# A change to a kernel

A Trainium2 kernel in Tile for eight cores. Each change is traced through the code before it is run; then its result is given, and at the end why.

## The inputs

From the reference program:

~~~python
D_MODEL = 2048
BATCH = 1
SEQ = 512
DEPTH = 1
CHUNK = 64
D_MIX = D_MODEL
SB_HEADS = 8
SB_HEAD_DIM = 128
SB_WIDTH = SB_HEADS * SB_HEAD_DIM
SB_BLOCK = 128
SG_GROUPS = 8
SG_WIDTH = D_MIX - SB_WIDTH
SG_GROUP_DIM = SG_WIDTH // SG_GROUPS
SG_BLOCK = 128
IN_WIDTH = 3 * SB_WIDTH + 2 * SG_WIDTH
PEER_HEADS = 8
PEER_N_KEYS = 128
PEER_N_EXPERTS = PEER_N_KEYS * PEER_N_KEYS
PEER_KEY_DIM = 128
PEER_TOPK = 16
PEER_TOKEN_BLOCK = 128
RMS_EPS = 1e-6
kernel_name = 'hybrid_stickbreak_gmlp_peer'
_drawn_inputs = setup_float32
def setup_float32(seed: int = 0) -> dict:
    key = jax.random.key(0)
    ks = jax.random.split(key, 16)
    f32 = jnp.float32
    nrm = lambda k, shape, scale: jax.random.normal(k, shape, f32) * scale
    gain = lambda k, shape: 1.0 + 0.02 * jax.random.normal(k, shape, f32)
    return {
        'x': jax.random.normal(ks[0], (BATCH, SEQ, D_MODEL), f32),
        'norm_mix': gain(ks[1], (DEPTH, D_MODEL)),
        'w_in': nrm(ks[2], (DEPTH, D_MODEL, IN_WIDTH), D_MODEL ** -0.5),
        'q_norm': gain(ks[3], (DEPTH, SB_HEAD_DIM)),
        'k_norm': gain(ks[4], (DEPTH, SB_HEAD_DIM)),
        'sg_norm': gain(ks[5], (DEPTH, SG_GROUPS, SG_GROUP_DIM)),
        'sg_w': nrm(ks[6], (DEPTH, SG_GROUPS, SG_BLOCK, SG_BLOCK), SG_BLOCK ** -0.5),
        'sg_b': 1.0 + 0.1 * jax.random.normal(ks[7], (DEPTH, SG_GROUPS, SG_BLOCK), f32),
        'out_norm_sb': gain(ks[8], (DEPTH, SB_WIDTH)),
        'out_norm_sg': gain(ks[9], (DEPTH, SG_WIDTH)),
        'w_out': nrm(ks[10], (DEPTH, D_MIX, D_MODEL), D_MIX ** -0.5),
        'norm_ffn': gain(ks[11], (DEPTH, D_MODEL)),
        'peer_w_query': nrm(ks[12], (DEPTH, D_MODEL, PEER_HEADS * 2 * PEER_KEY_DIM), D_MODEL ** -0.5),
        'peer_sub_keys': nrm(ks[13], (DEPTH, 2, PEER_N_KEYS, PEER_KEY_DIM), PEER_KEY_DIM ** -0.5),
        'peer_u': nrm(ks[14], (DEPTH, PEER_N_EXPERTS, D_MODEL), D_MODEL ** -0.5),
        'peer_v': nrm(ks[15], (DEPTH, PEER_N_EXPERTS, D_MODEL), PEER_HEADS ** -0.5),
    }
def setup_float32(seed=0):
    import zlib
    import numpy as np
    out = dict(_drawn_inputs(seed))
    spreads = {}
    factors = {'q_norm': 5.451,
     'k_norm': 5.368,
     'sg_norm': 4.2,
     'out_norm_sb': 3.449,
     'out_norm_sg': 3.451,
     'norm_ffn': 3.034}
    for name, (base, spread) in spreads.items():
        noise = np.random.default_rng([zlib.crc32(name.encode()), seed]).standard_normal(out[name].shape)
        drawn = base * np.exp(spread * noise) if base else spread * noise
        out[name] = __import__('jax').numpy.asarray(drawn.astype(out[name].dtype))
    for name, factor in factors.items():
        out[name] = (out[name] * factor).astype(out[name].dtype)
    return out
def setup_inputs():
    return {k: jnp.asarray(v).astype(jnp.bfloat16) for k, v in setup_float32(0).items()}
~~~

## The kernel

This version passes the check below. Parts that the changes do not touch are left out, as marked.

~~~python
from contextlib import ExitStack
import concourse.bass as bass
from concourse import mybir
from concourse.masks import make_identity
BF = mybir.dt.bfloat16
F32 = mybir.dt.float32
U32 = mybir.dt.uint32
AF = mybir.ActivationFunctionType
ALU = mybir.AluOpType
AX = mybir.AxisListType
GROUPS = [list(range(8))]
EPS = 1e-6
NEG = -3.0e38
KB = 1024
ET = mybir.EngineType
def input_shard_spec():
    s = ("core_a", "core_b", "hbm")
    return {
        "w_out": (None, None, s),
        "peer_w_query": (None, None, s),
        "peer_u": (None, s, None),
        "peer_v": (None, s, None),
        "sg_w": (None, s, None, None),
        "sg_b": (None, s, None),
        "sg_norm": (None, s, None),
        "out_norm_sb": (None, s),
        "out_norm_sg": (None, s),
        "norm_ffn": (None, s),
    }
def kernel(tc, ins, outs):
    nc = tc.nc
    out = outs[0]
    with ExitStack() as es:
        const = es.enter_context(tc.sbuf_pool(name="const", bufs=1))
        uvp = es.enter_context(tc.sbuf_pool(name="uvp", bufs=20))
        ph = es.enter_context(tc.sbuf_pool(name="ph", bufs=1))
        small = es.enter_context(tc.sbuf_pool(name="small", bufs=1))
        psb = es.enter_context(tc.psum_pool(name="psb", bufs=5))
        pst = es.enter_context(tc.psum_pool(name="pst", bufs=1))
        psu = es.enter_context(tc.psum_pool(name="psu", bufs=2))
        es.enter_context(tc.manual_schedule(engines={ET.PE, ET.DVE, ET.Activation}))
        def big(name):
            return psb.tile([128, 512], F32, name=name, tag="big")
        def tpb(name):
            return pst.tile([128, 1024], BF, name=name, tag="tp")
        def tpf(name):
            return pst.tile([128, 512], F32, name=name, tag="tp")
        def utp(name):
            return psu.tile([128, 1024], BF, name=name, tag="utp")
        def sm(shape, name, dt=F32):
            return small.tile(shape, dt, name=name, tag=name)
        pid = nc.sync.partition_id()
        xt = []
        for t in range(4):
            x_t = ph.tile([128, 2048], BF, name=f"x{t}", offset=t * 4 * KB)
            nc.sync.dma_start(out=x_t[:], in_=ins["x"][0, t * 128:(t + 1) * 128, :])
            xt.append(x_t)
        prow = const.tile([16, 128], BF, name="prow")
        prowq = const.tile([2, 128], BF, name="prowq")
        prows = const.tile([3, 128], BF, name="prows")
# ... lines 61 to 63 left out
        for c in range(4):
            w_c = ph.tile([128, 4, 640], BF, name=f"win{c}", offset=40 * KB + c * 5 * KB)
            win.append(w_c)
        def load_w(cols):
            for c in range(4):
                for s in cols:
                    src = wn[0, c * 512:(c + 1) * 512, bass.ds(pid * 128 + s * 1024, 128)]
                    nc.sync.dma_start(out=win[c][:, :, s * 128:(s + 1) * 128],
                                      in_=src.rearrange("(k p) c -> p k c", p=128))
        load_w((0,))
        nc.sync.dma_start(out=prowq[0:1, :], in_=ins["q_norm"][:, :])
        nc.sync.dma_start(out=prowq[1:2, :], in_=ins["k_norm"][:, :])
        load_w((1, 4, 3, 2))
        nc.sync.dma_start(out=prows[0:1, :], in_=ins["sg_norm"][0, :, :])
        nc.sync.dma_start(out=prows[1:2, :], in_=ins["out_norm_sb"][:, :])
        nc.sync.dma_start(out=prows[2:3, :], in_=ins["out_norm_sg"][:, :])
        nfrow = const.tile([1, 256], BF, name="nfrow")
        nc.sync.dma_start(out=nfrow[:], in_=ins["norm_ffn"][:, :])
        sgb = const.tile([1, 128], BF, name="sgb")
        nc.sync.dma_start(out=sgb[:], in_=ins["sg_b"][0, :, :])
        sgw = const.tile([128, 128], BF, name="sgw")
        nc.sync.dma_start(out=sgw[:], in_=ins["sg_w"][0, 0, :, :])
        skey = const.tile([128, 2, 128], BF, name="skey")
        nc.sync.dma_start(out=skey[:], in_=ins["peer_sub_keys"][0].rearrange("s n k -> n s k"))
        x_own = const.tile([128, 4, 256], BF, name="x_own")
        nc.sync.dma_start(out=x_own[:], in_=ins["x"][0, :, bass.ds(pid * 256, 256)].rearrange("(t p) c -> p t c", p=128))
        def load_u(g):
            us = uvp.tile([128, 2048], BF, name="us", tag="uv")
            nc.sync.dma_start(out=us[:], in_=ins["peer_u"][0, g * 128:(g + 1) * 128, :])
            return us
        zsel = const.tile([128, 15], F32, name="zsel")
        nc.vector.memset(zsel[:], 0.0)
        nc.vector.memset(zsel[:, 7:8], 1.0)
        omask = const.tile([128, 8], F32, name="omask")
        nc.sync.dma_start(out=omask[:], in_=zsel[:, bass.ds(pid, 8)])
        ident = const.tile([128, 128], BF, name="ident")
        make_identity(nc, ident[:])
        identf = const.tile([128, 128], F32, name="identf")
        make_identity(nc, identf[:])
        ones = const.tile([128, 128], BF, name="ones")
        nc.gpsimd.memset(ones[:], 1.0)
        onesf = const.tile([128, 128], F32, name="onesf")
        nc.gpsimd.memset(onesf[:], 1.0)
        negones = const.tile([128, 128], BF, name="negones")
        nc.gpsimd.memset(negones[:], -1.0)
        negtri = const.tile([128, 128], BF, name="negtri")
        nc.gpsimd.affine_select(out=negtri[:], in_=negones[:], pattern=[[-1, 128]], compare_op=ALU.is_ge,
                                fill=0.0, base=0, channel_multiplier=1)
        strict = const.tile([128, 128], F32, name="strict")
        nc.gpsimd.affine_select(out=strict[:], in_=onesf[:], pattern=[[1, 128]], compare_op=ALU.is_gt,
                                fill=0.0, base=0, channel_multiplier=-1)
        zeros = const.tile([128, 128], BF, name="zeros")
        nc.gpsimd.memset(zeros[:], 0.0)
        maskneg = const.tile([128, 128], BF, name="maskneg")
        nc.gpsimd.affine_select(out=maskneg[:], in_=zeros[:], pattern=[[1, 128]], compare_op=ALU.is_gt,
                                fill=-30000.0, base=0, channel_multiplier=-1)
        eps = const.tile([128, 1], F32, name="eps")
        nc.gpsimd.memset(eps[:], EPS)
        iota = const.tile([128, 128, 16], BF, name="iota")
        nc.gpsimd.iota(iota[:], pattern=[[1, 128], [0, 16]], base=0, channel_multiplier=0,
                       allow_small_or_imprecise_dtypes=True)
        iota16 = const.tile([128, 16, 64], BF, name="iota16")
        nc.gpsimd.iota(iota16[:], pattern=[[1, 16], [0, 64]], base=0, channel_multiplier=0,
                       allow_small_or_imprecise_dtypes=True)
        nc.scalar.preload_act_table_set("natural_log_exp_and_others")
        def rstd_act(dst, src, scale):
            nc.scalar.activation(dst, src, AF.Ln, scale=scale, bias=eps[:, 0:1])
            nc.scalar.activation(dst, dst, AF.Exp, scale=-0.5)
        def hilo(pay, src, o=512, n=4):
            nc.vector.tensor_copy(pay[:, o:o + n], src)
            nc.vector.tensor_tensor(out=pay[:, o + n:o + 2 * n], in0=src, in1=pay[:, o:o + n], op=ALU.subtract)
        def sumhilo(dst, allv, o=512, n=4):
            v = allv[:, :, o:o + 2 * n].rearrange("p r (h t) -> p t h r", h=2)
            nc.vector.tensor_reduce(out=dst, in_=v, axis=AX.XY, op=ALU.add)
        gp = tpb("gp")
        nc.tensor.transpose(gp[:, 0:16], prow[0:16, :], ident[0:16, 0:16])
        gmix = const.tile([128, 16], F32, name="gmix")
        nc.vector.tensor_copy(gmix[:], gp[:, 0:16])
        ssx = sm([128, 8], "ssx")
        rsx = sm([128, 4], "rsx")
        junk = ph.tile([128, 1024], BF, name="junk", offset=20 * KB)
        junk2 = ph.tile([128, 1024], BF, name="junk2", offset=22 * KB)
        def xsq(t):
            nc.scalar.activation(junk[:], xt[t][:, 0:1024], AF.Square, accum_out=ssx[:, t:t + 1])
            nc.vector.scalar_tensor_tensor(out=junk2[:], in0=xt[t][:, 1024:2048], scalar=1.0,
                                           in1=xt[t][:, 1024:2048], op0=ALU.mult, op1=ALU.mult,
                                           accum_out=ssx[:, 4 + t:5 + t])
        hT = ph.tile([128, 16, 512], BF, name="hT", offset=24 * KB)
        xsq(0)
        for pr in range(2):
            for k4 in range(4):
                tp = psb.tile([128, 1024], BF, name=f"xT{pr}{k4}", tag="big") if k4 % 2 else utp(f"xT{pr}{k4}")
                for h in range(2):
                    for k in range(4):
                        kt = k4 * 4 + k
                        nc.tensor.transpose(tp[:, k * 256 + h * 128:k * 256 + h * 128 + 128],
                                            xt[2 * pr + h][:, kt * 128:(kt + 1) * 128], ident[:])
                for k in range(4):
                    kt = k4 * 4 + k
                    dst = hT[:, kt, pr * 256:(pr + 1) * 256]
                    if kt % 16 in (0, 2, 4, 5, 7, 9, 11, 13, 15):
                        nc.vector.tensor_scalar(out=dst, in0=tp[:, k * 256:(k + 1) * 256],
                                                scalar1=gmix[:, kt:kt + 1], scalar2=None, op0=ALU.mult)
                    else:
                        nc.scalar.activation(dst, tp[:, k * 256:(k + 1) * 256], AF.Copy, scale=gmix[:, kt:kt + 1])
            if pr == 0:
                xsq(1)
        xsq(2)
        xsq(3)
        nc.vector.tensor_tensor(out=rsx[:], in0=ssx[:, 0:4], in1=ssx[:, 4:8], op=ALU.add)
        rstd_act(rsx[:], rsx[:], 1.0 / 2048)
        def bcast_rows(dst, col, n, pool, name):
            p = tpf(name + "P")
            for t in range(n):
                dg = pool(f"{name}dg{t}")
                nc.vector.tensor_scalar(out=dg[:], in0=identf[:], scalar1=col[:, t:t + 1], scalar2=None, op0=ALU.mult)
                nc.tensor.matmul(p[:, t * 128:(t + 1) * 128], onesf[:], dg[:], start=True, stop=True)
            nc.vector.tensor_copy(dst, p[:, 0:n * 128])
        ut = []
        ust = [load_u(g) for g in range(16)]
        fills = [0, None]
        def fill(n, act_share=(1, 3)):
            for _ in range(n):
                i = fills[0]
                if i >= 32:
                    return
                g, hf = i // 2, i % 2
                if hf == 0:
                    ut.append(uvp.tile([128, 16, 128], BF, name="ut", tag="uv"))
                tp = utp(f"ut{g}{hf}")
                for k in range(8):
                    kt = hf * 8 + k
                    nc.tensor.transpose(tp[:, k * 128:(k + 1) * 128], ust[g][:, kt * 128:(kt + 1) * 128], ident[:])
                dst = ut[g][:, hf * 8:(hf + 1) * 8, :].rearrange("p k e -> p (k e)")
                if i % 5 in act_share:
                    nc.scalar.copy(dst, tp[:])
                else:
                    nc.vector.tensor_copy(dst, tp[:])
                fills[0] += 1
        def wcol(kt, s, n=1):
            return win[kt // 4][:, kt % 4, s * 128:(s + n) * 128]
        with tc.sbuf_pool(name="att", bufs=1) as att:
            def projT(s_, name):
                p = big(name)
                for kt in range(16):
                    nc.tensor.matmul(p[:], wcol(kt, s_), hT[:, kt, :], start=kt == 0, stop=kt == 15)
                return p
            def projt(s_, name, ts=(0, 1, 2, 3), p=None):
                p = p or big(name)
                for t in ts:
                    for kt in range(16):
                        nc.tensor.matmul(p[:, t * 128:(t + 1) * 128], hT[:, kt, t * 128:(t + 1) * 128], wcol(kt, s_),
                                         start=kt == 0, stop=kt == 15)
                return p
            qP = projT(0, "qP")
            gpq = utp("gpq")
            nc.tensor.transpose(gpq[:, 0:2], prowq[0:2, :], ident[0:2, 0:2])
            gqk = const.tile([128, 2], F32, name="gqk")
            nc.vector.tensor_copy(gqk[:], gpq[:, 0:2])
            nc.vector.tensor_scalar(out=gqk[:, 0:1], in0=gqk[:, 0:1], scalar1=128.0 ** -0.5, scalar2=None, op0=ALU.mult)
            rbx = ph.tile([128, 512], F32, name="rbx", offset=17 * KB)
            bcast_rows(rbx[:], rsx, 4, lambda nm: att.tile([128, 128], F32, name=nm, tag="dgx", bufs=2), "rbx")
            kP = projT(1, "kP")
            def qk1(src, name):
                qx = ph.tile([128, 512], F32, name=name + "x", offset=12 * KB)
                nc.vector.tensor_tensor(out=qx[:], in0=src[:], in1=rbx[:], op=ALU.mult)
                sq = att.tile([128, 512], BF, name=name + "sq")
                nc.scalar.activation(sq[:], qx[:], AF.Square)
                ms = tpf(name + "ms")
                nc.tensor.matmul(ms[:], ones[:], sq[:], start=True, stop=True)
                return qx, ms
            def qk2(qx, ms, gain, name):
                rs = att.tile([128, 512], F32, name="qkrs", bufs=2)
                rstd_act(rs[:], ms[:], 1.0 / 128)
                dst = att.tile([128, 512], F32, name=name + "n")
                nc.vector.scalar_tensor_tensor(out=dst[:], in0=qx[:], scalar=gain, in1=rs[:],
                                               op0=ALU.mult, op1=ALU.mult)
                return dst
            qx, qms = qk1(qP, "q")
            kx = ph.tile([128, 512], F32, name="kx", offset=14 * KB)
            nc.vector.tensor_tensor(out=kx[:], in0=kP[:], in1=rbx[:], op=ALU.mult)
            qn = qk2(qx, qms, gqk[:, 0:1], "q")
            ksq = att.tile([128, 512], BF, name="ksq")
# ... lines 247 to 254 left out
            z2 = psu.tile([128, 512], F32, name="z2", tag="utp")
# ... lines 256 to 272 left out
            def nabs(i):
                z_, n, _ = grp[i]
                ab[i] = ph.tile([128, n], F32, name=f"ab{i}", offset=i * 2 * KB)
                nc.scalar.activation(ab[i][:], z_[:, 0:n], AF.Abs)
                nc.scalar.activation(ab[i][:], ab[i][:], AF.Exp, scale=-1.0)
                nc.scalar.activation(ab[i][:], ab[i][:], AF.Ln, bias=1.0)
            def spl_(i):
                z_, n, diag = grp[i]
                f = ph.tile([128, n], F32, name=f"sp{i}", offset=6 * KB + i * 2 * KB)
                nc.vector.scalar_tensor_tensor(out=f[:], in0=z_[:, 0:n], scalar=0.0, in1=ab[i][:],
                                               op0=ALU.max, op1=ALU.add)
                for a, b in diag:
                    nc.vector.tensor_tensor(out=f[:, a:b], in0=f[:, a:b], in1=strict[:], op=ALU.mult)
                sph[i] = att.tile([128, n], BF, name=f"sph{i}")
                spl[i] = att.tile([128, n], BF, name=f"spl{i}")
                nc.vector.tensor_copy(sph[i][:], f[:])
                nc.vector.tensor_tensor(out=spl[i][:], in0=f[:], in1=sph[i][:], op=ALU.subtract)
            nabs(0)
            nabs(1)
            spl_(0)
            nabs(2)
            spl_(1)
            spl_(2)
            hv = [[sph[1][:, 0:512], spl[1][:, 0:512]], [sph[0][:, 0:384], spl[0][:, 0:384]],
                  [sph[2][:, 0:256], spl[2][:, 0:256]], [sph[0][:, 384:512], spl[0][:, 384:512]]]
            gains = const.tile([128, 3], F32, name="gains")
            nc.vector.tensor_copy(gains[:], gp2[:, 0:3])
            sgwT = const.tile([128, 128], BF, name="sgwT")
            nc.vector.tensor_copy(sgwT[:], gp2[:, 128:256])
            nc.vector.memset(sgwT[64:128, 0:64], 0.0)
            skT = const.tile([128, 2, 128], F32, name="skT")
# ... lines 304 to 306 left out
            nc.tensor.matmul(bBp[:, 128:384], ones[0:1, :], nfrow[0:1, :], start=True, stop=True)
            bB = const.tile([128, 384], F32, name="bB")
            nc.vector.tensor_copy(bB[:], bBp[:, 0:384])
            us_ = ph.tile([128, 512], F32, name="us_", offset=20 * KB)
            nc.vector.tensor_tensor(out=us_[:], in0=uP[:], in1=rbx[:], op=ALU.mult)
            vg = att.tile([128, 512], F32, name="vg")
            for t in range(4):
                nc.scalar.activation(vg[:, t * 128:(t + 1) * 128], gP[:, t * 128:(t + 1) * 128], AF.Gelu,
                                     scale=rsx[:, t:t + 1])
            uT = att.tile([128, 512], BF, name="uT")
            nc.scalar.activation(uT[:], us_[:], AF.Gelu)
            ssv = sm([128, 4], "ssv")
            vsq = ph.tile([128, 512], F32, name="vsq", offset=22 * KB)
            nc.vector.tensor_tensor(out=vsq[:], in0=vg[:], in1=vg[:], op=ALU.mult)
            nc.vector.tensor_reduce(out=ssv[:], in_=vsq[:].rearrange("p (t c) -> p t c", t=4), axis=AX.X, op=ALU.add)
            rsv = sm([128, 4], "rsv")
            rstd_act(rsv[:], ssv[:], 1.0 / 128)
            wj = [None] * 4
            for j in (3, 2, 1, 0):
                n = 512 - 128 * j
# ... lines 327 to 334 left out
                wj[j] = att.tile([128, n], BF, name=f"w{j}")
                nc.scalar.activation(wj[j][:], z_[:, 0:n], AF.Exp)
            vb = att.tile([128, 4, 128], BF, name="vb")
            nc.vector.tensor_tensor(out=vb[:], in0=vg[:].rearrange("p (t c) -> p t c", t=4),
                                    in1=rsv[:].unsqueeze(2).to_broadcast([128, 4, 128]), op=ALU.mult)
            mP = big("mP")
            for t in range(4):
                nc.tensor.matmul(mP[:, t * 128:(t + 1) * 128], vb[:, t, :], sgwT[:], start=True, stop=True)
            vv = att.tile([128, 512], BF, name="vv")
# ... lines 344 to 349 left out
            ysg = att.tile([128, 512], F32, name="ysg")
            nc.vector.scalar_tensor_tensor(out=ysg[:].rearrange("p (t c) -> p t c", t=4),
                                           in0=mP[:].rearrange("p (t c) -> p t c", t=4), scalar=gains[:, 0:1],
                                           in1=bB[:, 0:128].unsqueeze(1).to_broadcast([128, 4, 128]),
                                           op0=ALU.mult, op1=ALU.add)
            nc.vector.tensor_tensor(out=ysg[:], in0=ysg[:], in1=uT[:], op=ALU.mult)
            def send_y(src, gain, name):
                pay = att.tile([128, 520], BF, name=name + "pay")
                sq = att.tile([128, 512], BF, name=name + "ysq")
                nc.scalar.activation(sq[:], src, AF.Square)
                nc.vector.tensor_scalar(out=pay[:, 0:512], in0=src, scalar1=gain, scalar2=None, op0=ALU.mult)
                sp = tpf(name + "ss")
                for t in range(4):
                    nc.tensor.matmul(sp[:, t:t + 1], sq[:, t * 128:(t + 1) * 128], ones[:, 0:1], start=True, stop=True)
                hilo(pay, sp[:, 0:4])
                return pay
            pay_sg = send_y(ysg[:], gains[:, 2:3], "sg")
            pay_sb = send_y(yP[:], gains[:, 1:2], "sb")
            ysg_all = ph.tile([128, 8, 520], BF, name="sgall", offset=60 * KB)
            ysb_all = ph.tile([128, 8, 520], BF, name="sball", offset=69 * KB)
            with tc.collective(replica_groups=GROUPS, shared_outs=[ysg_all[:], ysb_all[:]], sems=2) as cc:
                i0 = cc.remote_dma_broadcast_einops(ysg_all[:], pay_sg[:], remote_sem=cc.sems[0], repeat="R p f -> S p R f")
                i1 = cc.remote_dma_broadcast_einops(ysb_all[:], pay_sb[:], remote_sem=cc.sems[1], repeat="R p f -> S p R f")
                cc.wait_inc(cc.sems[0], i0, acquire=[ysg_all[:]])
                cc.wait_inc(cc.sems[1], i1, acquire=[ysb_all[:]])
            fill(8)
            wo = ph.tile([128, 16, 256], BF, name="wo", offset=40 * KB)
            nc.sync.dma_start(out=wo[:], in_=ins["w_out"][0].rearrange("(k p) c -> p k c", p=128))
            wq = ph.tile([128, 16, 256], BF, name="wq", offset=48 * KB)
            nc.sync.dma_start(out=wq[:], in_=ins["peer_w_query"][0].rearrange("(k p) c -> p k c", p=128))
            def ystat(allv, name):
                rs = sm([128, 4], name)
                sumhilo(rs[:], allv)
                rstd_act(rs[:], rs[:], 1.0 / 1024)
                return rs
            rs_sg = ystat(ysg_all, "rssg")
            xP = []
            x1t = ph.tile([128, 4, 256], F32, name="x1t", offset=24 * KB)
            for t in range(4):
                p = big(f"xP{t}")
                xP.append(p)
                for r in range(8):
                    nc.tensor.matmul(p[:, 0:256], ysg_all[:, r, t * 128:(t + 1) * 128], wo[:, 8 + r, :],
                                     start=r == 0, stop=r == 7)
                nc.vector.scalar_tensor_tensor(out=x1t[:, t, :], in0=p[:, 0:256], scalar=rs_sg[:, t:t + 1],
                                               in1=x_own[:, t, :], op0=ALU.mult, op1=ALU.add)
            fill(3)
            rs_sb = ystat(ysb_all, "rssb")
            x1 = const.tile([128, 4, 256], BF, name="x1")
            ss2 = sm([128, 4], "ss2")
            xgs = [None] * 4
            def x1_mm(t):
                p = xP[t]
                for r in range(8):
                    nc.tensor.matmul(p[:, 256:512], ysb_all[:, r, t * 128:(t + 1) * 128], wo[:, r, :],
                                     start=r == 0, stop=r == 7)
            def x1_el(t):
                x1f = ph.tile([128, 256], F32, name=f"x1f{t}", offset=28 * KB + t * KB)
                nc.vector.scalar_tensor_tensor(out=x1f[:], in0=xP[t][:, 256:512], scalar=rs_sb[:, t:t + 1],
                                               in1=x1t[:, t, :], op0=ALU.mult, op1=ALU.add)
                xg = ph.tile([128, 256], BF, name=f"xg{t}", offset=32 * KB + t * 512)
                nc.vector.tensor_tensor(out=xg[:], in0=x1f[:], in1=bB[:, 128:384], op=ALU.mult)
                xgs[t] = xg
                jk = ph.tile([128, 256], BF, name=f"jk{t}", offset=34 * KB + t * 512)
                nc.scalar.activation(jk[:], x1f[:], AF.Square, accum_out=ss2[:, t:t + 1])
                nc.scalar.copy(x1[:, t, :], x1f[:])
            h2p = [tpb("h2p0"), utp("h2p1")]
            h2pay = []
            def x1_tr(t):
                hf, i = t // 2, t % 2
                for j in range(2):
                    nc.tensor.transpose(h2p[hf][:, j * 256 + i * 128:j * 256 + (i + 1) * 128],
                                        xgs[t][:, j * 128:(j + 1) * 128], ident[:])
            def x1_pay(hf):
                pay = ph.tile([128, 516], BF, name=f"h2pay{hf}", offset=36 * KB + hf * 2 * KB)
                hilo(pay, ss2[:, 2 * hf:2 * hf + 2], 512, 2)
                nc.vector.tensor_copy(pay[:, 0:512], h2p[hf][:, 0:512])
                h2pay.append(pay)
            x1_mm(0)
            x1_el(0)
# ... lines 430 to 441 left out
            h2 = [ph.tile([128, 8, 516], BF, name=f"h2{hf}", offset=hf * 8256) for hf in range(2)]
            with tc.collective(replica_groups=GROUPS, shared_outs=[h[:] for h in h2], sems=2) as cc:
                inc = [cc.remote_dma_broadcast_einops(h2[hf][:], h2pay[hf][:], remote_sem=cc.sems[hf],
                                                      repeat="R p f -> S p R f") for hf in range(2)]
                for hf in range(2):
                    cc.wait_inc(cc.sems[hf], inc[hf], acquire=[h2[hf][:]])
            fill(7)
        kts = [(r, j) for r in range(8) for j in range(2)]
        h2s = ph.tile([128, 16, 512], BF, name="h2s", offset=60 * KB)
        with tc.sbuf_pool(name="gb", bufs=1) as gb:
            qa = [big("qa0"), big("qa1")]
            rs2 = sm([128, 4], "rs2")
            def h2stat(hf):
                hs = slice(2 * hf, 2 * hf + 2)
                sumhilo(rs2[:, hs], h2[hf], 512, 2)
                rstd_act(rs2[:, hs], rs2[:, hs], 1.0 / 2048)
                rb = gb.tile([128, 256], BF, name=f"rb{hf}")
                return hs, rb
            def qmm(hf, m):
                for i, (r, j) in enumerate(kts):
                    nc.tensor.matmul(qa[m][:, hf * 256:(hf + 1) * 256], wq[:, 2 * r + j, m * 128:(m + 1) * 128],
                                     h2[hf][:, r, j * 256:(j + 1) * 256], start=i == 0, stop=i == 15)
            def h2scale(hf, rb):
                for r in range(8):
                    nc.vector.tensor_tensor(out=h2s[:, 2 * r:2 * r + 2, hf * 256:(hf + 1) * 256],
                                            in0=h2[hf][:, r, 0:512].rearrange("p (j t) -> p j t", j=2),
                                            in1=rb[:].unsqueeze(1).to_broadcast([128, 2, 256]), op=ALU.mult)
            rbs = []
            for hf in range(2):
                qmm(hf, 0)
                hs, rb = h2stat(hf)
                bcast_rows(rb[:], rs2[:, hs], 2,
                           lambda nm: gb.tile([128, 128], F32, name=nm, tag="dg2", bufs=2), f"rb{hf}")
                qmm(hf, 1)
                h2scale(hf, rb)
            qs = [None, None]
            qsq = [None, None]
            for m in range(2):
                qs[m] = ph.tile([128, 512], F32, name=f"qs{m}", offset=56 * KB + m * 2 * KB)
                qsq[m] = ph.tile([128, 512], BF, name=f"qsq{m}", offset=21 * KB + m * KB)
                nc.scalar.copy(qs[m][:], qa[m][:])
            for m in range(2):
                nc.scalar.activation(qsq[m][:], qa[m][:], AF.Square)
            fill(2, ())
            act = ph.tile([128, 16, 512], BF, name="act", offset=24 * KB)
            AC = (0, 1, 2, 3, 4)
            def ustage(g):
                ap_ = big(f"a{g}")
                for i in range(16):
                    nc.tensor.matmul(ap_[:], ut[g][:, i, :], h2s[:, i, :], start=i == 0, stop=i == 15)
                nc.scalar.activation(act[:, g, :], ap_[:], AF.Gelu)
            sP = [big("s1P"), big("s2P")]
            for m in range(2):
                for t in range(4):
                    nc.tensor.matmul(sP[m][:, t * 128:(t + 1) * 128], qs[m][:, t * 128:(t + 1) * 128], skT[:, m, :],
                                     start=True, stop=True)
            ssqP = tpf("ssqP")
            for t in range(4):
                for m in range(2):
                    nc.tensor.matmul(ssqP[:, t:t + 1], qsq[m][:, t * 128:(t + 1) * 128], ones[:, 0:1],
                                     start=m == 0, stop=m == 1)
            ssq = sm([128, 4], "ssq")
            nc.scalar.copy(ssq[:], ssqP[:, 0:4])
            sc = sm([128, 4], "sc")
            nc.vector.tensor_tensor(out=sc[:], in0=rs2[:], in1=rs2[:], op=ALU.mult)
            nc.vector.tensor_tensor(out=sc[:], in0=sc[:], in1=ssq[:, 0:4], op=ALU.mult)
            rstd_act(sc[:], sc[:], 1.0 / 256)
            for g in range(5):
                ustage(g)
                fill(4, AC)
            tv = gb.tile([128, 2, 4, 16], F32, name="tv")
            ti = gb.tile([128, 2, 4, 16], U32, name="ti")
            for m in range(2):
                for t in range(4):
                    s_in = sP[m][:, t * 128:(t + 1) * 128]
                    wk = gb.tile([128, 128], F32, name="wk", bufs=2)
# ... lines 518 to 522 left out
            tib = gb.tile([128, 2, 64], BF, name="tib")
            nc.vector.tensor_copy(tib[:], ti[:].rearrange("p m t k -> p m (t k)"))
            cand = ph.tile([128, 4, 16, 16], F32, name="cand", offset=16896)
            nc.vector.tensor_tensor(out=cand[:], in0=tv[:, 0, :, :].unsqueeze(3).to_broadcast([128, 4, 16, 16]),
                                    in1=tv[:, 1, :, :].unsqueeze(2).to_broadcast([128, 4, 16, 16]), op=ALU.add)
            cv = gb.tile([128, 4, 16], F32, name="cv")
            ci = gb.tile([128, 4, 16], U32, name="ci")
            for t in range(4):
                c_in = cand[:, t, :, :].rearrange("p a b -> p (a b)")
                wk2 = gb.tile([128, 256], F32, name="wk2", bufs=2)
# ... lines 533 to 537 left out
            trip = gb.tile([128, 3, 64], BF, name="trip")
            gd = gb.tile([128, 4, 16], F32, name="gd")
# ... lines 540 to 546 left out
            nc.vector.tensor_tensor(out=trip[:, 2, :].rearrange("p (t k) -> p t k", t=4), in0=gd[:],
                                    in1=gz[:].unsqueeze(2).to_broadcast([128, 4, 16]), op=ALU.mult)
            ab2 = gb.tile([128, 2, 64], U32, name="ab2")
            civ = ci[:].rearrange("p t k -> p (t k)")
            nc.vector.tensor_scalar(out=ab2[:, 0, :], in0=civ, scalar1=4, scalar2=None, op0=ALU.logical_shift_right)
            nc.vector.tensor_scalar(out=ab2[:, 1, :], in0=civ, scalar1=15, scalar2=None, op0=ALU.bitwise_and)
            abb = gb.tile([128, 2, 64], BF, name="abb")
            nc.vector.tensor_copy(abb[:], ab2[:])
            for m in range(2):
                eq = gb.tile([128, 16, 64], BF, name="eq")
# ... lines 557 to 559 left out
                pr_ = ph.tile([128, 4, 16, 16], BF, name=f"pr{m}", offset=56 * KB + m * 2 * KB)
                nc.vector.tensor_tensor(out=pr_[:], in0=eqv,
                                        in1=tib[:, m, :].rearrange("p (t a) -> p t a", t=4).unsqueeze(2).to_broadcast([128, 4, 16, 16]),
                                        op=ALU.mult)
                with nc.allow_low_precision("integers below 128 are exact in bf16"):
                    nc.vector.tensor_reduce(out=trip[:, m, :].rearrange("p (t k) -> p t k", t=4), in_=pr_[:],
                                            axis=AX.X, op=ALU.add)
            ustage(5)
            ustage(6)
            src = gb.tile([16, 8, 3, 64], BF, name="src")
            for q0, qn_ in ((0, 2), (2, 1)):
# ... lines 571 to 575 left out
                for q in range(q0, q0 + qn_):
                    nc.vector.tensor_copy(src[:, :, q, :],
                                          tr[0:16, (q - q0) * 512:(q - q0 + 1) * 512].rearrange("p (s t) -> p s t", s=8))
            ustage(7)
            ustage(8)
            rec = gb.tile([128, 3, 64], BF, name="rec")
            with tc.collective(replica_groups=GROUPS, shared_outs=[rec[:]], sems=1) as cc:
# ... lines 583 to 586 left out
            gs = ph.tile([128, 128, 64], BF, name="gs", offset=40 * KB)
            for c in range(4):
                oh2 = gb.tile([128, 128, 16], BF, name="oh2", bufs=2)
                oh1 = gb.tile([128, 128, 16], BF, name="oh1", bufs=2)
                tsl = slice(c * 16, (c + 1) * 16)
                nc.vector.tensor_tensor(out=oh2[:], in0=iota[:],
                                        in1=rec[:, 1, tsl].unsqueeze(1).to_broadcast([128, 128, 16]), op=ALU.is_equal)
                nc.vector.tensor_tensor(out=oh1[:], in0=iota[:],
                                        in1=rec[:, 0, tsl].unsqueeze(1).to_broadcast([128, 128, 16]), op=ALU.is_equal)
                nc.vector.tensor_tensor(out=oh1[:], in0=oh1[:],
                                        in1=rec[:, 2, tsl].unsqueeze(1).to_broadcast([128, 128, 16]), op=ALU.mult)
                ustage(9 + c)
                for b in range(4):
                    gp4 = psu.tile([128, 512], F32, name=f"gp{c}{b}", tag="utp")
                    for i in range(4):
                        t = b * 4 + i
                        nc.tensor.matmul(gp4[:, i * 128:(i + 1) * 128], oh2[:, :, t], oh1[:, :, t], start=True, stop=True)
                    t0 = c * 16 + b * 4
                    dst = gs[:, :, t0:t0 + 4].rearrange("p i t -> p t i")
                    srcv = gp4[:].rearrange("p (t i) -> p t i", t=4)
                    nc.scalar.copy(dst, srcv)
            grec = ph.tile([128, 8, 16, 64], BF, name="grec", offset=0)
            with tc.collective(replica_groups=GROUPS, shared_outs=[grec[:]], sems=1) as cc:
                inc = cc.remote_dma_broadcast_einops(
                    grec[:].rearrange("p r g t -> p r (g t)"),
# ... lines 612 to 614 left out
            for g in range(13, 16):
                ustage(g)
            vt = []
            for g in range(16):
                v_g = uvp.tile([128, 2048], BF, name="vt", tag="uv")
                nc.sync.dma_start(out=v_g[:], in_=ins["peer_v"][0, g * 128:(g + 1) * 128, :])
                vt.append(v_g)
            for g in range(16):
                nc.vector.tensor_tensor(out=act[:, g, :].rearrange("p (r t) -> p r t", r=8),
                                        in0=act[:, g, :].rearrange("p (r t) -> p r t", r=8),
                                        in1=grec[:, :, g, :], op=ALU.mult)
            pend = []
            def finish_piece():
                t, pi, d0, d1, base, rcv = pend.pop(0)
                nd = d1 - d0
                oc = ph.tile([128, nd * 64], BF, name=f"oc{t}{pi}", offset=56 * KB + t * 512 + d0 * 128)
                with nc.allow_low_precision("summed in fp32, rounded once"):
                    nc.vector.tensor_reduce(out=oc[:], in_=rcv[:].rearrange("p r f -> p f r"), axis=AX.X, op=ALU.add)
                orow = ph.tile([128, 8, nd, 64], BF, name=f"orow{t}{pi}", offset=40 * KB + base)
# ... lines 634 to 641 left out
            for t in range(4):
                pieces = ((0, 4),) if t < 3 else ((0, 3), (3, 4))
                for pi, (d0, d1) in enumerate(pieces):
                    nd = d1 - d0
                    base = (t % 2) * 4 * KB + pi * 3 * KB
                    part = ph.tile([128, 8, nd, 64], BF, name=f"part{t}{pi}", offset=base)
# ... lines 648 to 661 left out
                    rcv = ph.tile([128, 8, nd * 64], BF, name=f"rcv{t}{pi}", offset=8 * KB + base)
# ... lines 663 to 670 left out
~~~

## The check

Each version is built for the chip and then run in the instruction-level simulator with its race detector on. The run must end, and the outputs must be finite and agree with the reference within bounds. A version can fail by a data race, a semaphore race, a deadlock, NaN or inf, wrong values, a read of memory that it has not written, or a refusal by the build. The simulator fills memory that was never written with NaN and refuses most reads of bytes that still belong to an earlier tile. Tile gives a tile its slot at its first write; tiles of one tag take their slots in the order in which the code first writes them, while other ready work may be reordered; a deadlock over slots is found when the kernel is built.

## Change 1, to the kernel above

~~~diff
--- before.py
+++ after.py
@@ -87,9 +87,9 @@
         nc.sync.dma_start(out=skey[:], in_=ins["peer_sub_keys"][0].rearrange("s n k -> n s k"))
         x_own = const.tile([128, 4, 256], BF, name="x_own")
         nc.sync.dma_start(out=x_own[:], in_=ins["x"][0, :, bass.ds(pid * 256, 256)].rearrange("(t p) c -> p t c", p=128))
-        def load_u(g):
+        def load_u(g, eng=None):
             us = uvp.tile([128, 2048], BF, name="us", tag="uv")
-            nc.sync.dma_start(out=us[:], in_=ins["peer_u"][0, g * 128:(g + 1) * 128, :])
+            (eng or nc.sync).dma_start(out=us[:], in_=ins["peer_u"][0, g * 128:(g + 1) * 128, :])
             return us
         zsel = const.tile([128, 15], F32, name="zsel")
         nc.vector.memset(zsel[:], 0.0)
@@ -161,7 +161,7 @@
                 for k in range(4):
                     kt = k4 * 4 + k
                     dst = hT[:, kt, pr * 256:(pr + 1) * 256]
-                    if kt % 16 in (0, 2, 4, 5, 7, 9, 11, 13, 15):
+                    if k4 in ((0, 2), (0, 2, 3))[pr]:
                         nc.vector.tensor_scalar(out=dst, in0=tp[:, k * 256:(k + 1) * 256],
                                                 scalar1=gmix[:, kt:kt + 1], scalar2=None, op0=ALU.mult)
                     else:
@@ -180,7 +180,18 @@
                 nc.tensor.matmul(p[:, t * 128:(t + 1) * 128], onesf[:], dg[:], start=True, stop=True)
             nc.vector.tensor_copy(dst, p[:, 0:n * 128])
         ut = []
-        ust = [load_u(g) for g in range(16)]
+        wo = []
+        wq = []
+        for h in (1, 0):
+            w = uvp.tile([128, 8, 256], BF, name="wo", tag="uv")
+            nc.sync.dma_start(out=w[:], in_=ins["w_out"][0, h * 1024:(h + 1) * 1024, :].rearrange("(k p) c -> p k c", p=128))
+            wo.insert(0, w)
+        for h in range(2):
+            w = uvp.tile([128, 8, 256], BF, name="wq", tag="uv")
+            nc.sync.dma_start(out=w[:], in_=ins["peer_w_query"][0, h * 1024:(h + 1) * 1024, :].rearrange("(k p) c -> p k c", p=128))
+            wq.append(w)
+        NRAW = 9
+        ust = [load_u(g) for g in range(NRAW)]
         fills = [0, None]
         def fill(n, act_share=(1, 3)):
             for _ in range(n):
@@ -200,6 +211,8 @@
                 else:
                     nc.vector.tensor_copy(dst, tp[:])
                 fills[0] += 1
+                if hf == 1 and len(ust) < 16:
+                    ust.append(load_u(len(ust), nc.scalar))
         def wcol(kt, s, n=1):
             return win[kt // 4][:, kt % 4, s * 128:(s + n) * 128]
         with tc.sbuf_pool(name="att", bufs=1) as att:
@@ -222,7 +235,7 @@
             nc.vector.tensor_copy(gqk[:], gpq[:, 0:2])
             nc.vector.tensor_scalar(out=gqk[:, 0:1], in0=gqk[:, 0:1], scalar1=128.0 ** -0.5, scalar2=None, op0=ALU.mult)
             rbx = ph.tile([128, 512], F32, name="rbx", offset=17 * KB)
-            bcast_rows(rbx[:], rsx, 4, lambda nm: att.tile([128, 128], F32, name=nm, tag="dgx", bufs=2), "rbx")
+            bcast_rows(rbx[:], rsx, 4, lambda nm: att.tile([128, 128], F32, name=nm, tag="dgx", bufs=4), "rbx")
             kP = projT(1, "kP")
             def qk1(src, name):
                 qx = ph.tile([128, 512], F32, name=name + "x", offset=12 * KB)
@@ -292,6 +305,21 @@
             spl_(0)
             nabs(2)
             spl_(1)
+            us_ = ph.tile([128, 512], F32, name="us_", offset=20 * KB)
+            nc.vector.tensor_tensor(out=us_[:], in0=uP[:], in1=rbx[:], op=ALU.mult)
+            vg = att.tile([128, 512], F32, name="vg")
+            for t in range(4):
+                nc.scalar.activation(vg[:, t * 128:(t + 1) * 128], gP[:, t * 128:(t + 1) * 128], AF.Gelu,
+                                     scale=rsx[:, t:t + 1])
+            uT = att.tile([128, 512], BF, name="uT")
+            nc.scalar.activation(uT[:], us_[:], AF.Gelu)
+            ssv = sm([128, 4], "ssv")
+            vsq = ph.tile([128, 512], F32, name="vsq", offset=22 * KB)
+            nc.vector.tensor_tensor(out=vsq[:], in0=vg[:], in1=vg[:], op=ALU.mult)
+            nc.vector.tensor_reduce(out=ssv[:], in_=vsq[:].rearrange("p (t c) -> p t c", t=4), axis=AX.X, op=ALU.add)
+            nc.scalar.preload_act_table_set("natural_log_exp_and_others")
+            rsv = sm([128, 4], "rsv")
+            rstd_act(rsv[:], ssv[:], 1.0 / 128)
             spl_(2)
             hv = [[sph[1][:, 0:512], spl[1][:, 0:512]], [sph[0][:, 0:384], spl[0][:, 0:384]],
                   [sph[2][:, 0:256], spl[2][:, 0:256]], [sph[0][:, 384:512], spl[0][:, 384:512]]]
@@ -307,20 +335,6 @@
             nc.tensor.matmul(bBp[:, 128:384], ones[0:1, :], nfrow[0:1, :], start=True, stop=True)
             bB = const.tile([128, 384], F32, name="bB")
             nc.vector.tensor_copy(bB[:], bBp[:, 0:384])
-            us_ = ph.tile([128, 512], F32, name="us_", offset=20 * KB)
-            nc.vector.tensor_tensor(out=us_[:], in0=uP[:], in1=rbx[:], op=ALU.mult)
-            vg = att.tile([128, 512], F32, name="vg")
-            for t in range(4):
-                nc.scalar.activation(vg[:, t * 128:(t + 1) * 128], gP[:, t * 128:(t + 1) * 128], AF.Gelu,
-                                     scale=rsx[:, t:t + 1])
-            uT = att.tile([128, 512], BF, name="uT")
-            nc.scalar.activation(uT[:], us_[:], AF.Gelu)
-            ssv = sm([128, 4], "ssv")
-            vsq = ph.tile([128, 512], F32, name="vsq", offset=22 * KB)
-            nc.vector.tensor_tensor(out=vsq[:], in0=vg[:], in1=vg[:], op=ALU.mult)
-            nc.vector.tensor_reduce(out=ssv[:], in_=vsq[:].rearrange("p (t c) -> p t c", t=4), axis=AX.X, op=ALU.add)
-            rsv = sm([128, 4], "rsv")
-            rstd_act(rsv[:], ssv[:], 1.0 / 128)
             wj = [None] * 4
             for j in (3, 2, 1, 0):
                 n = 512 - 128 * j
@@ -373,10 +387,6 @@
                 cc.wait_inc(cc.sems[0], i0, acquire=[ysg_all[:]])
                 cc.wait_inc(cc.sems[1], i1, acquire=[ysb_all[:]])
             fill(8)
-            wo = ph.tile([128, 16, 256], BF, name="wo", offset=40 * KB)
-            nc.sync.dma_start(out=wo[:], in_=ins["w_out"][0].rearrange("(k p) c -> p k c", p=128))
-            wq = ph.tile([128, 16, 256], BF, name="wq", offset=48 * KB)
-            nc.sync.dma_start(out=wq[:], in_=ins["peer_w_query"][0].rearrange("(k p) c -> p k c", p=128))
             def ystat(allv, name):
                 rs = sm([128, 4], name)
                 sumhilo(rs[:], allv)
@@ -389,11 +399,10 @@
                 p = big(f"xP{t}")
                 xP.append(p)
                 for r in range(8):
-                    nc.tensor.matmul(p[:, 0:256], ysg_all[:, r, t * 128:(t + 1) * 128], wo[:, 8 + r, :],
+                    nc.tensor.matmul(p[:, 0:256], ysg_all[:, r, t * 128:(t + 1) * 128], wo[1][:, r, :],
                                      start=r == 0, stop=r == 7)
                 nc.vector.scalar_tensor_tensor(out=x1t[:, t, :], in0=p[:, 0:256], scalar=rs_sg[:, t:t + 1],
                                                in1=x_own[:, t, :], op0=ALU.mult, op1=ALU.add)
-            fill(3)
             rs_sb = ystat(ysb_all, "rssb")
             x1 = const.tile([128, 4, 256], BF, name="x1")
             ss2 = sm([128, 4], "ss2")
@@ -401,7 +410,7 @@
             def x1_mm(t):
                 p = xP[t]
                 for r in range(8):
-                    nc.tensor.matmul(p[:, 256:512], ysb_all[:, r, t * 128:(t + 1) * 128], wo[:, r, :],
+                    nc.tensor.matmul(p[:, 256:512], ysb_all[:, r, t * 128:(t + 1) * 128], wo[0][:, r, :],
                                      start=r == 0, stop=r == 7)
             def x1_el(t):
                 x1f = ph.tile([128, 256], F32, name=f"x1f{t}", offset=28 * KB + t * KB)
@@ -445,7 +454,7 @@
                                                       repeat="R p f -> S p R f") for hf in range(2)]
                 for hf in range(2):
                     cc.wait_inc(cc.sems[hf], inc[hf], acquire=[h2[hf][:]])
-            fill(7)
+            fill(5)
         kts = [(r, j) for r in range(8) for j in range(2)]
         h2s = ph.tile([128, 16, 512], BF, name="h2s", offset=60 * KB)
         with tc.sbuf_pool(name="gb", bufs=1) as gb:
@@ -459,7 +468,7 @@
                 return hs, rb
             def qmm(hf, m):
                 for i, (r, j) in enumerate(kts):
-                    nc.tensor.matmul(qa[m][:, hf * 256:(hf + 1) * 256], wq[:, 2 * r + j, m * 128:(m + 1) * 128],
+                    nc.tensor.matmul(qa[m][:, hf * 256:(hf + 1) * 256], wq[(2 * r + j) // 8][:, (2 * r + j) % 8, m * 128:(m + 1) * 128],
                                      h2[hf][:, r, j * 256:(j + 1) * 256], start=i == 0, stop=i == 15)
             def h2scale(hf, rb):
                 for r in range(8):
@@ -485,11 +494,16 @@
             fill(2, ())
             act = ph.tile([128, 16, 512], BF, name="act", offset=24 * KB)
             AC = (0, 1, 2, 3, 4)
-            def ustage(g):
+            def ustage(g, hooks=()):
                 ap_ = big(f"a{g}")
                 for i in range(16):
+                    for at, fn in hooks:
+                        if at == i:
+                            fn()
                     nc.tensor.matmul(ap_[:], ut[g][:, i, :], h2s[:, i, :], start=i == 0, stop=i == 15)
                 nc.scalar.activation(act[:, g, :], ap_[:], AF.Gelu)
+            def fa():
+                fill(1, AC)
             sP = [big("s1P"), big("s2P")]
             for m in range(2):
                 for t in range(4):
@@ -507,8 +521,7 @@
             nc.vector.tensor_tensor(out=sc[:], in0=sc[:], in1=ssq[:, 0:4], op=ALU.mult)
             rstd_act(sc[:], sc[:], 1.0 / 256)
             for g in range(5):
-                ustage(g)
-                fill(4, AC)
+                ustage(g, ((0, fa), (5, fa), (10, fa)))
             tv = gb.tile([128, 2, 4, 16], F32, name="tv")
             ti = gb.tile([128, 2, 4, 16], U32, name="ti")
             for m in range(2):
@@ -564,7 +577,7 @@
                 with nc.allow_low_precision("integers below 128 are exact in bf16"):
                     nc.vector.tensor_reduce(out=trip[:, m, :].rearrange("p (t k) -> p t k", t=4), in_=pr_[:],
                                             axis=AX.X, op=ALU.add)
-            ustage(5)
+            ustage(5, ((0, fa), (5, fa), (10, fa)))
             ustage(6)
             src = gb.tile([16, 8, 3, 64], BF, name="src")
             for q0, qn_ in ((0, 2), (2, 1)):
@@ -595,8 +608,7 @@
                                         in1=rec[:, 0, tsl].unsqueeze(1).to_broadcast([128, 128, 16]), op=ALU.is_equal)
                 nc.vector.tensor_tensor(out=oh1[:], in0=oh1[:],
                                         in1=rec[:, 2, tsl].unsqueeze(1).to_broadcast([128, 128, 16]), op=ALU.mult)
-                ustage(9 + c)
-                for b in range(4):
+                def gchunk(b, c=c, oh1=oh1, oh2=oh2):
                     gp4 = psu.tile([128, 512], F32, name=f"gp{c}{b}", tag="utp")
                     for i in range(4):
                         t = b * 4 + i
@@ -605,6 +617,7 @@
                     dst = gs[:, :, t0:t0 + 4].rearrange("p i t -> p t i")
                     srcv = gp4[:].rearrange("p (t i) -> p t i", t=4)
                     nc.scalar.copy(dst, srcv)
+                ustage(9 + c, [(4 * b, lambda b=b: gchunk(b)) for b in range(4)])
             grec = ph.tile([128, 8, 16, 64], BF, name="grec", offset=0)
             with tc.collective(replica_groups=GROUPS, shared_outs=[grec[:]], sems=1) as cc:
                 inc = cc.remote_dma_broadcast_einops(
~~~

### Trace

1. The hunks in order.
   - `load_u` gains an engine argument (tag "uv").
   - The hT evacuation chooses its engine by `k4` (psb/utp banks, hT).
   - `wo` and `wq` become four 4 KiB "uv" tiles loaded on sync, with raw `us` loads cut to 9.
   - `fill` issues later `us` loads on the ACT queue.
   - `dgx` goes to bufs=4.
   - The us_/vg/uT/vsq/rsv block moves before `spl_(2)`, with a table preload.
   - The old wo/wq tiles at 40 and 48 KB go.
   - Indices become `wo[1][:, r]`, `wo[0][:, r]`, `wq[..//8][:, ..%8]`.
   - `fill(3)` goes and `fill(7)` becomes `fill(5)`.
   - `ustage` takes hooks: fills go inside ustage 0 to 5, and `gchunk` inside ustage 9 to 12.

2. Engine choice. For pr=0, k4=0,2 go to DVE and 1,3 to ACT; for pr=1, k4=0,2,3 go to DVE and 1 to ACT. Each (pr, k4, k) still writes its own hT columns exactly once, with the scale `gmix[:, kt:kt+1]`. One `tp` bank now has one reading engine, so two engines no longer share it.

3. Weight shapes and order. `[128, 8, 256]` BF is 8·256·2 = 4096 bytes, equal to `us` at 2048·2. The loop `for h in (1, 0)` with `wo.insert(0, w)` leaves wo[0] with rows 0–1023 and wo[1] with rows 1024–2047. Old `wo[:, 8 + r]` covered rows 1024+128r, and `wo[1][:, r]` is the same. For wq, 2r+j = 0 gives (0,0), 7 gives (0,7), 8 gives (1,0), 15 gives (1,7). All are written by the sync DMAs before use. Values agree.

4. Fill counts. Printed calls give 8, 5, 2, then 15 in ustage 0–4 and 3 in ustage 5: 33, capped at 32. Does any ustage read a `ut` not yet filled? Before ustage(0), 15 halves exist, so ut[0..6] are complete. By the end of ustage(4), 30 halves exist, so ut[0..14]; in ustage(5) halves 30 and 31 complete ut[15]. Further fills in left-out lines could only advance this. Raw loads: finishing half 1 of g=0 loads us9, g=1 loads us10, and so on to g=6 loading us15. `ust[g]` for g≥9 is appended while filling g−9, so the list index exists on every trip.

5. Slots of "uv", 20 of them. First-write order is wo1, wo0, wq0, wq1, us0–us8 (13 live), ut0, us9, ut1, us10, ut2, us11, ut3, us12, ut4, us13 and on. Each `us_g` dies after its 16 transposes. After ut0/us9 there are 14 live; after ut1/us10, 15; ut2/us11, 16; ut3/us12, 17, at the end of fill(8). The xP and x1 matmuls then free both wo tiles: 15. ut4/us13 gives 16, ut5/us14 17, ut6 18 before us6 dies. After qmm frees wq, ut plus remaining us is 16. The peak never exceeds 19, so a freed slot is always at hand.

6. Could us12 or us13 on the in-order ACT queue wait for a slot held by wo or wq, closing a cycle? In strict rotation us13, the 23rd tile, would fall on wq0's slot. ACT would then wait for qmm(1,1), while `h2stat(0)` needs ACT for `rstd_act`, and the PE would sit in `bcast_rows` before qmm(1,·): a deadlock. But slots are drawn from a free pool, not by fixed rotation. When us13 is placed, us0–us4 and spare slots are free with all readers earlier in program order. So the load waits at most on transposes already ahead of it, and the cycle does not form.

7. vt tiles follow ut15 in write order. Sixteen need slots vacated by us and ut. ut[g] dies at its ustage, all printed earlier than the vt loop. The loads go on sync, and no ustage needs anything from them.

8. Hooked ustage. Is an accumulation group disturbed by transposes or `gp4` matmuls between its matmuls? `ap_` is a psb bank, while utp tiles are psu banks; the Trainium skill confines `first_mm` clearing to the bank written, so the `big` partial sum stays. The first hook at i=0 runs before `start=True`. On ACT, fill copies precede the closing Gelu. The PE waits for a utp slot whose copy depends on earlier PE work, and the Gelu waits for PE work that needs those copies, `h2s` and, in ustage 9 to 12, `oh1` and `oh2`, from VectorE work issued before. No cycle.

9. gchunk. `lambda b=b: gchunk(b)` is called inside the same trip of c, and c, oh1, oh2 are bound as defaults. The b values fire at i=0, 4, 8, 12, all below 16, so t0 for c=0 is 0, 4, 8, 12 and for c=3 is 48 to 60: all 64 gs columns get written before grec's collective. oh tiles for c come from DVE work issued before. With bufs=2, c=2 waits for PE chunk 0, which precedes it.

10. Moved block. us_ at 20–22 KB and vsq at 22–24 KB meet ab (0–5), sp (6–11) and rbx (17–19) nowhere; junk and junk2 were there and their accesses are long issued. `uP` and `gP` are made in left-out lines. Lines 304–306 sit between skT's allocation and bBp's matmul; no line there is needed by the block as far as is printed. It needs uP, gP, rbx, rsx, eps. DVE reaches `spl_(2)` after vsq, which waits on ACT's Gelu, itself queued after nabs(2), whose input comes from the PE earlier. ACT waits on no spl_(2). The preload puts back the set with Ln and Exp for rstd_act; a table load does not alter data.

11. Removed wo/wq at 40–56 KB. Their waits against win's last reads go with them. The next printed tenant of 40–56 KB is gs, written by ACT long after, its address overlap tracked like other offset tiles. Readers of the old wo and wq names are all re-indexed in the printed lines.

12. Space. `dgx` adds 1024 bytes. Printed sums: const about 18688, uvp 81920, ph to 78976, small about 320, att 31296 including the growth: about 211200 of about 212,800 usable. The margin is about 1,600 bytes. Left-out lines might hold more att tiles, so the total cannot be closed; the printed tiles fit.

13. ACT-issued loads are plain bf16 copies DRAM to SBUF with 128 partitions, legal for a hardware-generated DMA as the Trainium skill describes. Their completion is tracked by the generated semaphores before `us9+` is transposed.

14. Weighing. No certain fault is visible. The riskiest new access is the us13 load on ACT while wq is still held; it is closed by free-pool placement with under 20 live tiles. SBUF space is the second doubt. Lines left out, including part of finish_piece, are not judged. The forecast is a pass.

Verdict before the run: it passes the check (chance of passing: 77 in 100).

### Result

The version passed the check.

## Why change 1 passed

A near version deadlocked:

~~~text
concourse.bass_interp.DeadlockException: Deadlock detected!
Tile ut_1014 (needed by I-1024, InstTensorCopy from kernel.py::212) is waiting for a slot of tag 'uv' of pool 'uvp' (bufs=17); all of that tag's slots are held by us_1012, us_352, us_354, us_356, us_760, us_783, us_806, us_829, us_989, ut_739, ut_762, ut_785, ut_808, ut_968, ut_991, wq_336, wq_338.
If the tiles on a line above must be live at the same time, raise bufs= for their tag or give some of them another tag.
Core 0, ins I-1049, InstTensorReduce from kernel.py::137 deadlocked waiting for instruction I-1024, InstTensorCopy from kernel.py::212 to start in instruction I-1049
[cut]
~~~

From that version to this one:

~~~diff
--- before.py
+++ after.py
@@ -33,5 +33,5 @@
     with ExitStack() as es:
         const = es.enter_context(tc.sbuf_pool(name="const", bufs=1))
-        uvp = es.enter_context(tc.sbuf_pool(name="uvp", bufs=17))
+        uvp = es.enter_context(tc.sbuf_pool(name="uvp", bufs=20))
         ph = es.enter_context(tc.sbuf_pool(name="ph", bufs=1))
         small = es.enter_context(tc.sbuf_pool(name="small", bufs=1))
@@ -88,7 +88,7 @@
         x_own = const.tile([128, 4, 256], BF, name="x_own")
         nc.sync.dma_start(out=x_own[:], in_=ins["x"][0, :, bass.ds(pid * 256, 256)].rearrange("(t p) c -> p t c", p=128))
-        def load_u(g):
+        def load_u(g, eng=None):
             us = uvp.tile([128, 2048], BF, name="us", tag="uv")
-            nc.sync.dma_start(out=us[:], in_=ins["peer_u"][0, g * 128:(g + 1) * 128, :])
+            (eng or nc.sync).dma_start(out=us[:], in_=ins["peer_u"][0, g * 128:(g + 1) * 128, :])
             return us
         zsel = const.tile([128, 15], F32, name="zsel")
@@ -213,5 +213,5 @@
                 fills[0] += 1
                 if hf == 1 and len(ust) < 16:
-                    ust.append(load_u(len(ust)))
+                    ust.append(load_u(len(ust), nc.scalar))
         def wcol(kt, s, n=1):
             return win[kt // 4][:, kt % 4, s * 128:(s + n) * 128]
~~~

The place most likely to break is `fill(5)`, ahead of the query matmuls. First writes in tag "uv" give this count: the four weight tiles plus us0 to us8 make 13, and after `fill(8)` there are 17. The output matmuls then free both wo tiles, leaving 15. ut4 and us13 make 16, and ut5 and us14 make 17. The fifth half opens ut6 while the second half of us6 is still unread, so 18 tiles must be live. Both wq tiles stay held until `qmm(1, 1)`, which comes later.

The near version had `bufs=17`. Its message lists exactly the 17 holders of that moment: six ut, nine us and two wq. ut_1014 is the seventh ut. Its copy I-1024 waits for a slot, and I-1049, a TensorReduce on the same in-order VectorE, waits behind it; counted from the hunk headers, line 137 is the reduce in `sumhilo`, and the next `sumhilo` after `fill(5)` is the one in `h2stat`. Without it `bcast_rows` cannot feed TensorE, which never reaches the qmm that would release wq. us6 cannot free either, since the transposes of its second half, in `fill(2, ())`, come on TensorE after those query matmuls.

`bufs=20` covers 18 with two to spare. The rule, that the tiles live together must fit bufs, comes from the message. Moving later loads to `nc.scalar` does not change this count.

On a chip. No chip run of this version is shown, and a pass in the simulator leaves that open.

The trace in hindsight. Step 5 decided it: its walk reaches "ut6 18 before us6 dies", the same 18 that the near version's 17 slots could not hold. No step's conclusion is false, but step 6 is wrong in one detail: us12 is the 21st tile in 20 slots and is written before the wo tiles are freed, so at least one slot of us0–us3 is already reused when us13 is placed. Five slots are free then, which is still enough. Step 5's "peak never exceeds 19" is a loose bound; its own largest count is 18. Step 6 examined a load stuck on the ACT queue, whereas the message shows a stuck ut copy on VectorE; the held wq tiles and the bcast wait are the same. The pass settles step 12's doubt about space, and for the simulator step 10's about the moved block. Steps 4, 10, 11 and 12 leaned partly on left-out lines.

To carry over. When weights are moved into a rotating tag shared with streamed tiles, count the tiles live at each first write up to the last reader of those weights, including the moment when a new output tile opens while its source is still held, and compare the peak with bufs.
